# A change to a kernel

A Trainium2 kernel in raw Bass for eight cores. Each change is traced through the code before it is run; then its result is given, and at the end why.

## The inputs

From the reference program:

~~~python
D_MODEL = 1024
BATCH = 8
SEQ = 2048
DEPTH = 1
RET_HEADS = 4
RET_DK = 64
RET_DV = 128
RET_CHUNK = 128
RET_ROPE_BASE = 10000.0
SWA_HEADS = 8
SWA_KV_HEADS = 2
SWA_HEAD_DIM = 64
SWA_GROUP = SWA_HEADS // SWA_KV_HEADS
WINDOW = 128
SWA_BLOCK = WINDOW
NUM_BUCKETS = 32
MAX_DISTANCE = 128
RET_QK = RET_HEADS * RET_DK
RET_V = RET_HEADS * RET_DV
SWA_Q = SWA_HEADS * SWA_HEAD_DIM
SWA_KV = SWA_KV_HEADS * SWA_HEAD_DIM
D_MIX = RET_V + SWA_Q
SPLIT_SIZES = (RET_QK, RET_QK, RET_V, RET_V, SWA_Q, SWA_KV, SWA_KV, SWA_Q)
D_IN = sum(SPLIT_SIZES)
NORM_EPS = 1e-6
GN_EPS = 1e-5
NEG_INF = -1e30
def setup_inputs(seed: int = 0) -> dict:
    key = jax.random.key(seed)
    ks = jax.random.split(key, 9)
    f32 = jnp.float32
    x = jax.random.normal(ks[0], (BATCH, SEQ, D_MODEL), f32)
    norm_w = 1.0 + 0.02 * jax.random.normal(ks[1], (D_MODEL,), f32)
    w_in = jax.random.normal(ks[2], (D_MODEL, D_IN), f32) * D_MODEL ** -0.5
    ret_norm_w = 1.0 + 0.02 * jax.random.normal(ks[3], (RET_V,), f32)
    q_norm_w = 1.0 + 0.02 * jax.random.normal(ks[4], (SWA_HEAD_DIM,), f32)
    k_norm_w = 1.0 + 0.02 * jax.random.normal(ks[5], (SWA_HEAD_DIM,), f32)
    sinks = 0.5 * jax.random.normal(ks[6], (SWA_HEADS,), f32)
    rel_bias = 0.1 * jax.random.normal(ks[7], (NUM_BUCKETS, SWA_HEADS), f32)
    w_out = jax.random.normal(ks[8], (D_MIX, D_MODEL), f32) * D_MIX ** -0.5
    return {"x": x, "norm_w": norm_w, "w_in": w_in, "ret_norm_w": ret_norm_w,
            "q_norm_w": q_norm_w, "k_norm_w": k_norm_w, "sinks": sinks,
            "rel_bias": rel_bias, "w_out": w_out}
~~~

## The kernel

This version passes the check below. Parts that the changes do not touch are left out, as marked.

~~~python
import math
from contextlib import ExitStack
import numpy as np
import concourse.bass as bass
import concourse.mybir as mybir
from concourse.bass_utils import run_bass_kernel_spmd
F32 = mybir.dt.float32
BF16 = mybir.dt.bfloat16
AF = mybir.ActivationFunctionType
ALU = mybir.AluOpType
AX = mybir.AxisListType
D_MODEL = 1024
SEQ = 2048
NT = SEQ // 128
D_IN = 2816
# ... lines 16 to 18 left out
C_QK, C_V, C_RG, C_SQ, C_SKV, C_SG = 0, 512, 1024, 1536, 2048, 2304
LEAD = 4
NXS = 4
# ... lines 22 to 36 stand in the diff
    return sum(p[4] // 2 for p in PIECES[:n + 1])
def pieces_of(matrix, c0):
    return [n for n, p in enumerate(PIECES) if p[0] == matrix and p[1] == c0]
# ... lines 40 to 70 left out
def build_nc():
# ... lines 72 to 75 left out
    win_d = din("w_in", [D_MODEL, D_IN])
    wout_d = din("w_out", [D_MODEL, D_MODEL])
# ... lines 78 to 81 left out
    with ExitStack() as es:
        def sb(name, shape, dt=F32):
            return es.enter_context(nc.sbuf_tensor("s_" + name, list(shape), dt))
        def sem(name):
            return es.enter_context(nc.semaphore(name))
        def sems(text):
            return [sem(name) for name in text.split()]
        w_in_bf = sb("w_in_bf", [128, 8, D_IN], BF16)
        w_out_bf = sb("w_out_bf", [128, 8, D_MODEL], BF16)
        par = sb("par", [128, P_N])
# ... lines 92 to 100 left out
        EBc = sb("EBc", [128, 8, 128])
        EBp = sb("EBp", [128, 8, 128])
        st = [sb(f"st{i}", [128, D_MODEL]) for i in range(4)]
        xs = [sb(f"xs{i}", [128, D_MODEL]) for i in range(NXS)]
        xr = [sb(f"xr{i}", [128, D_MODEL]) for i in range(NXR)]
        rt = [sb(f"rt{i}", [128, 512]) for i in range(4)]
        ss = [sb(f"ss{i}", [128, 4]) for i in range(2)]
        xn = [sb(f"xn{i}", [128, D_MODEL], BF16) for i in range(2)]
# ... lines 109 to 133 left out
        bank = [es.enter_context(nc.psum_tensor(f"p_b{i}", [128, 512], F32)) for i in range(8)]
        def bank_bf(i):
            return bank[i][:, :].bitcast(BF16)
        Tst = par[:, P_RB:P_RB + 256].rearrange("p (a e) -> p a e", a=2)
        wslot = [st[0], st[1], st[2], st[3], xr[0], xr[1], xr[2], Pff, gates, ys]
# ... lines 139 to 152 stand in the diff
            return P_V[f] if f < LEAD else B_V
        def b_sq(f):
            return P_SQ[f] if f < LEAD else B_SQ
        def b_skv(f):
            return P_SKV[f] if f < LEAD else B_SKV
        dx = [sem(f"x_in{i}") for i in range(NXS)]
        dxr = [sem(f"x_again{i}") for i in range(NXR)]
        drt = [sem(f"rope_in{i}") for i in range(4)]
        dw = [sem(f"weights_in{i}") for i in range(10)]
        d_xT = [sem(f"xT_in{i}") for i in range(2)]
        d_qkT = [sem(f"qkT_in{i}") for i in range(2)]
        d_qnT = [sem(f"qnT_in{i}") for i in range(2)]
        d_mTr, d_mTs = sems("mT_ret mT_swa")
        d_par, d_ohb = sems("par_in ohb_in")
        d_out = [sem(f"out{i}") for i in range(2 * NXR)]
# ... lines 168 to 176 stand in the diff
            "dve_ag dve_y dve_den dve_rec dve_ms dve_ot dve_qkw dve_mt dve_kwq dve_EBc dve_EBp dve_cast")
        g_set, g_xn, g_qkr, g_p, g_mr, g_gs, g_cast = sems(
            "pool_set pool_xn pool_qkr pool_P pool_mr pool_gs pool_cast")
        def rot_view(table):
            return table.rearrange("p (h d) -> p h d", h=8).unsqueeze(2).to_broadcast([128, 8, 2, 32])
# ... lines 182 to 191 stand in the diff
            else:
                engine.wait_ge(d_qkT[t % 2], 16 * ((t - LEAD) // 2 + 1))
        def wait_qnT(engine, t):
            if t < LEAD:
                engine.wait_ge(a_qnT, t + 1)
            else:
                engine.wait_ge(d_qnT[t % 2], 16 * ((t - LEAD) // 2 + 1))
        def cast_operands(n, k):
            matrix, c0, cols, first, _ = PIECES[n]
            c = first + k
            out = (w_out_bf if matrix else w_in_bf)[:, c, c0:c0 + cols]
            scale = P_RW if matrix else P_NW
            return out, wslot[piece_slot(n)][:, k * cols:(k + 1) * cols], par[:, scale + c:scale + c + 1]
# ... lines 205 to 211 stand in the diff
                    last = max(n for n in range(len(PIECES)) if piece_slot(n) == 4 + t)
                    sp.wait_ge(v_cast, casts_done(last))
                    sp.wait_ge(g_cast, casts_done(last))
                else:
                    sp.wait_ge(d_out[2 * (t % NXR)], 16 * (t // NXR))
                    sp.wait_ge(d_out[2 * (t % NXR) + 1], 16 * (t // NXR))
                sp.dma_start(out=xr[t % NXR][:, :], in_=x_d[t * 128:(t + 1) * 128, :]).then_inc(dxr[t % NXR], 16)
            def load_rot(t):
# ... lines 220 to 241 stand in the diff
            def turn_qk(f):
                sp.wait_ge(g_qkr, 2 * f + 2)
                if f > LEAD:
                    sp.wait_ge(p_pr, f - LEAD)
                sp.dma_start_transpose(out=qkT[f % 5][:, :, :], in_=qkr[f % 5][:, :]).then_inc(d_qkT[f % 2], 16)
            def turn_qn(f):
                sp.wait_ge(v_qn, f + 1)
                sp.wait_ge(v_kn, 2 * f + 2)
                if f > LEAD + 1:
                    sp.wait_ge(p_s, n_scores(f - LEAD))
                sp.dma_start_transpose(out=qknT[f % 6][:, :, :], in_=qkn[f % 2][:, :]).then_inc(d_qnT[f % 2], 16)
            def turn_ret(t):
                sp.wait_ge(g_mr, t + 1)
                if t > 1:
                    sp.wait_ge(p_o, 2 * t - 2)
                sp.dma_start_transpose(out=mT[t % 2][:, 0:4, :], in_=mixed[:, 0:512]).then_inc(d_mTr, 16)
            def turn_swa(t):
                sp.wait_ge(v_ms, 2 * t + 2)
                if t > 1:
                    sp.wait_ge(p_o, 2 * t - 2)
                sp.dma_start_transpose(out=mT[t % 2][:, 4:8, :], in_=mixed[:, 512:1024]).then_inc(d_mTs, 16)
            load_x(0)
# ... lines 264 to 290 stand in the diff
                    turn_swa(t - 1)
                if t + 7 < NT:
                    load_x(t + 7)
                if t + 6 < NT:
                    load_rot(t + 6)
# ... lines 296 to 299 left out
                if f + 2 < NT:
                    turn_x(f + 2)
                if t > 0:
                    store(t - 1, 0)
# ... lines 304 to 309 stand in the diff
            store(NT - 1, 0)
            store(NT - 1, 1)
            for i in range(2 * NXR):
# ... lines 313 to 324 stand in the diff
            def project(t, out, c0, n, done):
                wait_xT(pe, t)
                for c in range(8):
                    if t == 0:
                        last = [m for m in pieces_of(0, c0) if PIECES[m][3] <= c][-1]
                        half = PIECES[last][4] // 2
                        k = c - PIECES[last][3]
                        if k < half:
                            pe.wait_ge(v_cast, casts_done(last) - half + k + 1)
                        if k >= half:
                            pe.wait_ge(g_cast, casts_done(last) - half + k - half + 1)
                    ins = pe.matmul(out[:, 0:n], xT[t % NXT][:, c, :], w_in_bf[:, c, c0:c0 + n],
# ... lines 337 to 396 stand in the diff
            def transpose_qn(f):
                pe.wait_ge(v_qn, f + 1)
                pe.wait_ge(v_kn, 2 * f + 2)
                for p in range(5):
                    ins = pe.transpose(T_QN[f][:, p * 128:(p + 1) * 128], qkn[f % 2][:, p * 128:(p + 1) * 128], ident[:, :])
                ins.then_inc(p_tqn, 1)
# ... lines 403 to 405 left out
                          qknT[t % 6][lo:lo + 64, 0:4, :].rearrange("p h i -> p (h i)"),
                          start=True, stop=True).then_inc(p_s, 1)
# ... lines 408 to 416 stand in the diff
                    pe.wait_ge(v_ot, 2 * t - 2)
                for g in range(2):
# ... lines 419 to 430 left out
                                    start=True, stop=True)
                ins.then_inc(p_ps, 1)
# ... lines 433 to 439 stand in the diff
                    ins = pe.matmul(B_KV[:, p * 256:(p + 1) * 256], qkr[t % 5][:, 256 + p * 128:256 + (p + 1) * 128],
                                    vb[t % 5][:, p * 256:(p + 1) * 256], start=True, stop=True)
# ... lines 442 to 455 left out
            def attend(t):
                pe.wait_ge(g_p, n_scores(t + 1))
                if t + 1 < NT:
# ... lines 459 to 465 stand in the diff
                    for hg in range(4):
                        ins = pe.matmul(out[:, hg, :], Pbf[2 * g][:, hg * 128:(hg + 1) * 128], vext[t % 6][:, g, :],
# ... lines 468 to 472 left out
            def out_proj(t, hf):
# ... lines 474 to 481 left out
                for c in range(8):
                    if t == 0:
                        last = [m for m in pieces_of(1, hf * 512) if PIECES[m][3] <= c][-1]
                        if c % 2 == 0:
                            pe.wait_ge(v_cast, casts_done(last))
                        if c % 2 == 1:
                            pe.wait_ge(g_cast, casts_done(last))
# ... lines 489 to 500 left out
                if i % 64 == 63:
                    ins.then_inc(p_e, 1)
# ... lines 503 to 535 stand in the diff
                ret_scores(t)
                if f < NT:
                    proj_sq(f)
# ... lines 539 to 541 left out
                if f < NT:
                    proj_skv(f)
# ... lines 544 to 548 left out
            out_proj(NT - 1, 0)
            out_proj(NT - 1, 1)
# ... lines 551 to 559 stand in the diff
                act.wait_ge(a_sum, t + 1)
                if t == 0:
                    act.wait_ge(v_set, 2)
                act.activation(ss[t % 2][:, 1:2], ss[t % 2][:, 0:1], AF.Ln, bias=eps6[:, 0:1],
# ... lines 564 to 569 stand in the diff
                act.activation(EBp[:, :, half * 64:(half + 1) * 64].rearrange("p h i -> p i h"),
                               B_E[half][:, :].rearrange("p (i h) -> p i h", h=8), AF.Exp,
                               bias=mtmp[:, 5:6], scale=1.0).then_inc(a_e, 1)
            def copy_v(f):
                act.wait_ge(p_v, f + 1)
                if f > LEAD:
                    act.wait_ge(p_pr, f - LEAD)
                act.activation(vb[f % 5][:, :], b_v(f)[:, :], AF.Copy).then_inc(a_vb, 1)
            def square_q(f):
                act.wait_ge(p_sq, f + 1)
                if f > 0:
                    act.wait_ge(v_redq, f)
                act.activation(sqj[:, 0:512], b_sq(f)[:, :], AF.Square).then_inc(a_sqq, 1)
            def square_k(f):
                act.wait_ge(p_skv, f + 1)
                if f > 0:
                    act.wait_ge(v_redk, f)
                act.activation(sqj[:, 512:640], b_skv(f)[:, 0:128], AF.Square).then_inc(a_sqk, 1)
            def copy_sv(f):
                if f == 0:
                    act.wait_ge(g_set, 8)
                if f > 5:
                    act.wait_ge(p_pv, 2 * (f - 4))
                act.activation(vext[f % 6][:, :, 0:64], b_skv(f)[:, 128:256].rearrange("p (g d) -> p g d", g=2),
                               AF.Copy).then_inc(a_vx, 1)
            def qk_norm(f):
                act.wait_ge(v_redq, f + 1)
                act.wait_ge(v_redk, f + 1)
                act.activation(ssq[f % 5][:, 10:20], ssq[f % 5][:, 0:10], AF.Ln, bias=eps6[:, 0:1],
                               scale=1.0 / 64).then_inc(a_lnq, 1)
                act.wait_ge(a_lnq, f + 1)
                if f > 4:
                    act.wait_ge(v_kn, 2 * f - 8)
                act.activation(ssq[f % 5][:, 20:30], ssq[f % 5][:, 10:20], AF.Exp, scale=-0.5).then_inc(a_rq, 1)
            def copy_qkT(f):
                act.wait_ge(p_tqk, f + 1)
                act.activation(qkT[f][:, :, :], T_QK[f][:, 0:512].rearrange("p (a t) -> p a t", a=4),
                               AF.Copy).then_inc(a_qkT, 1)
            def copy_qnT(f):
                act.wait_ge(p_tqn, f + 1)
                act.activation(qknT[f][:, :, :], T_QN[f][:, 0:640].rearrange("p (a t) -> p a t", a=5),
                               AF.Copy).then_inc(a_qnT, 1)
# ... lines 612 to 621 left out
            def exps(t, which):
                for g in range(2):
# ... lines 624 to 627 left out
                    act.activation(Pf[n % 2], (B_SP if which else B_SC)[g][:, :], AF.Exp, bias=mtmp[:, 6:7],
                                   scale=1.0).then_inc(a_p, 1)
            def gn_norm(t):
                act.wait_ge(v_ag, t + 1)
                b = bmv[t % 2]
                act.activation(b[:, 8:12], b[:, 0:8].rearrange("p (h s) -> p h s", s=2)[:, :, 1], AF.Ln,
                               bias=eps5[:, 0:1], scale=1.0).then_inc(a_lng, 1)
                act.wait_ge(a_lng, t + 1)
                if t > 1:
# ... lines 637 to 666 stand in the diff
                if f < NT:
# ... lines 668 to 673 stand in the diff
                    square_q(f)
                    square_k(f)
                    copy_sv(f)
                gn_norm(t)
                if f < NT:
                    qk_norm(f)
                gate_ret(t)
                gate_swa(t)
        def dve_program(dve):
            def cast(n):
                half = PIECES[n][4] // 2
                dve.wait_ge(dw[piece_slot(n)], 16 * slot_turn(n))
                for k in range(half):
                    out, landed, scale = cast_operands(n, k)
                    dve.tensor_scalar(out, landed, scale, None, ALU.mult, ALU.bypass).then_inc(v_cast, 1)
            def copy_xT(t):
                dve.wait_ge(p_x, t + 1)
                for hf in range(2):
                    dve.tensor_copy(xT[t][:, hf * 4:(hf + 1) * 4, :],
                                    T_X[t][:, hf * 512:(hf + 1) * 512].rearrange("p (c t) -> p c t", c=4)).then_inc(v_xT, 1)
            def rotate(f):
                dve.wait_ge(p_qk, f + 1)
                dve.wait_ge(drt[f % 4], 16 * (f // 4 + 1))
                if f > 0:
                    dve.wait_ge(g_qkr, 2 * f)
                dve.tensor_tensor(halves(t1), halves(b_qk(f)), rot_view(rt[f % 4][:, 0:256]), ALU.mult)
                dve.tensor_tensor(halves(t2), halves(b_qk(f)), rot_view(rt[f % 4][:, 256:512]), ALU.mult).then_inc(v_rot, 1)
            def sum_k(f):
                dve.wait_ge(a_sqk, f + 1)
                if f > 4:
                    dve.wait_ge(a_lnq, f - 4)
                dve.tensor_reduce(ssq[f % 5][:, 8:10], sqj[:, 512:640].rearrange("p (h d) -> p h d", h=2), AX.X,
                                  ALU.add).then_inc(v_redk, 1)
            def sum_q(f):
                dve.wait_ge(a_sqq, f + 1)
                if f > 4:
                    dve.wait_ge(a_lnq, f - 4)
                dve.tensor_reduce(ssq[f % 5][:, 0:8], sqj[:, 0:512].rearrange("p (h d) -> p h d", h=8), AX.X,
                                  ALU.add).then_inc(v_redq, 1)
            def scale_qk(f):
                dve.wait_ge(a_rq, f + 1)
                if 1 < f < LEAD + 2:
                    dve.wait_ge(p_tqn, f - 1)
                if f >= LEAD + 2:
                    wait_qnT(dve, f - 2)
                rrq = ssq[f % 5][:, 20:28].rearrange("p (g h) -> p h g", g=2).unsqueeze(3).to_broadcast([128, 4, 2, 64])
                dve.tensor_tensor(qkn[f % 2][:, 0:512].rearrange("p (h g d) -> p h g d", h=4, g=2),
                                  b_sq(f)[:, :].rearrange("p (g h d) -> p h g d", g=2, h=4), rrq, ALU.mult).then_inc(v_qn, 1)
                if f == 0:
                    dve.wait_ge(v_kwq, 2)
                for g in range(2):
                    dve.scalar_tensor_tensor(qkn[f % 2][:, 512 + g * 64:512 + (g + 1) * 64], b_skv(f)[:, g * 64:(g + 1) * 64],
                                             ssq[f % 5][:, 28 + g:29 + g], kwq_bc[:, g * 64:(g + 1) * 64],
                                             ALU.mult, ALU.mult).then_inc(v_kn, 1)
# ... lines 728 to 776 left out
            def denominators(t, g):
                dve.wait_ge(p_pv, 2 * t + g + 1)
                if t == 0:
                    dve.wait_ge(a_es, 1)
# ... lines 781 to 788 left out
            def mix_swa(t, g):
# ... lines 790 to 793 left out
                dve.tensor_tensor(mixed[:, 512 + g * 256:512 + (g + 1) * 256].rearrange("p (h d) -> p h d", h=4),
                                  out[:, :, 0:64], gs2[:, g * 256:(g + 1) * 256].rearrange("p (h d) -> p h d", h=4),
                                  ALU.mult).then_inc(v_ms, 1)
# ... lines 797 to 808 left out
            dve.tensor_tensor(res, rb, rb3[:, :], ALU.subtract).then_inc(v_rbm, 1)
# ... lines 810 to 812 left out
            dve.tensor_tensor(res, res, rbm[:, :], ALU.subtract).then_inc(v_rbm, 1)
# ... lines 814 to 817 left out
            dve.tensor_copy(ident[:, :], par[:, P_ID:P_ID + 128]).then_inc(v_ident, 1)
            qkw = t2[:, 0:64]
            dve.tensor_tensor(qkw, par[:, P_QW:P_QW + 64], par[:, P_KW:P_KW + 64], ALU.mult).then_inc(v_qkw, 1)
            dve.wait_ge(v_qkw, 1)
            dve.tensor_reduce(mtmp[:, 0:1], qkw, AX.X, ALU.max, apply_absolute_value=True).then_inc(v_mt, 1)
            dve.tensor_reduce(mtmp[:, 1:2], par[:, P_SK:P_SK + 8], AX.X, ALU.max).then_inc(v_mt, 1)
            dve.tensor_reduce(mtmp[:, 2:3], par[:, P_RB:P_RB + 256], AX.X, ALU.max).then_inc(v_mt, 1)
            for g in range(2):
                dve.tensor_scalar(kwq_bc[:, g * 64:(g + 1) * 64], qkw, 0.125, None, ALU.mult,
                                  ALU.bypass).then_inc(v_kwq, 1)
            dve.wait_ge(v_mt, 3)
            dve.tensor_scalar(mtmp[:, 5:6], mtmp[:, 2:3], -1.0, None, ALU.mult, ALU.bypass)
            dve.scalar_tensor_tensor(mtmp[:, 3:4], mtmp[:, 0:1], 8.0, mtmp[:, 2:3], ALU.mult, ALU.add).then_inc(v_mt, 1)
# ... lines 831 to 834 left out
            dve.tensor_tensor(mtmp[:, 6:7], mtmp[:, 2:3], mtmp[:, 4:5], ALU.subtract).then_inc(v_mt, 1)
            dve.wait_ge(v_mt, 6)
# ... lines 837 to 884 stand in the diff
                f = t + LEAD
                if f < NT:
                    rotate(f)
                if t == 0:
                    cast(sg[0])
# ... lines 890 to 897 stand in the diff
                if t + 1 < NT:
                    state_bf(t)
                if f < NT:
                    sum_q(f)
                    sum_k(f)
                normalize(t)
                if t > 0:
                    residual(t - 1, 0)
# ... lines 906 to 913 stand in the diff
                denominators(t, 1)
# ... lines 915 to 922 stand in the diff
            def cast(n):
                half = PIECES[n][4] // 2
                pool.wait_ge(dw[piece_slot(n)], 16 * slot_turn(n))
                for k in range(half, 2 * half):
                    out, landed, scale = cast_operands(n, k)
                    pool.tensor_scalar(out, landed, scale, 1.0, ALU.mult, ALU.mult).then_inc(g_cast, 1)
            def scale_x(t):
                pool.wait_ge(a_rs, t + 1)
                pool.tensor_scalar(xn[t % 2][:, :], xs[t % NXS][:, :], ss[t % 2][:, 2:3], 1.0, ALU.mult,
                                   ALU.mult).then_inc(g_xn, 1)
            def rotate(f):
                pool.wait_ge(v_rot, f + 1)
                if f > LEAD:
                    pool.wait_ge(p_kv, f - LEAD)
                a, b, o = halves(t1), halves(t2), halves(qkr[f % 5])
                pool.tensor_tensor(o[:, :, 0, :], a[:, :, 0, :], b[:, :, 1, :], ALU.subtract).then_inc(g_qkr, 1)
                pool.tensor_tensor(o[:, :, 1, :], a[:, :, 1, :], b[:, :, 0, :], ALU.add).then_inc(g_qkr, 1)
            def weigh_scores(t, which):
                EB = EBp if which else EBc
                if t == 0:
                    pool.wait_ge(v_ebc, 1)
                if t == 1 and which:
                    pool.wait_ge(v_ebp, 1)
                if t > 0:
                    pool.wait_ge(p_pv, 2 * t)
                for g in range(2):
                    n = n_scores(t) + 2 * which + g
                    pool.wait_ge(a_p, n + 1)
                    pool.tensor_tensor(Pbf[2 * g + which][:, :], Pf[n % 2],
                                       EB[:, g * 4:(g + 1) * 4, :].rearrange("p h i -> p (h i)"),
                                       ALU.mult).then_inc(g_p, 1)
            def mix_ret(t):
# ... lines 955 to 958 left out
                pool.tensor_tensor(mixed[:, 0:512], ybuf, gate_r, ALU.mult).then_inc(g_mr, 1)
            def gate_den(t, g):
# ... lines 961 to 964 left out
                pool.tensor_tensor(gs2[:, g * 256:(g + 1) * 256].rearrange("p (h d) -> p h d", h=4),
                                   gate_s[:, g * 256:(g + 1) * 256].rearrange("p (h d) -> p h d", h=4),
                                   den[t % 2][:, 8 + g * 4:8 + (g + 1) * 4].unsqueeze(2).to_broadcast([128, 4, 64]),
                                   ALU.mult).then_inc(g_gs, 1)
# ... lines 969 to 971 left out
                pool.memset(vext[i][:, :, :], 1.0).then_inc(g_set, 1)
# ... lines 973 to 1023 stand in the diff
            block.scalar(act_program)
# ... lines 1025 to 1029 left out
def kernel(x, norm_w, w_in, ret_norm_w, q_norm_w, k_norm_w, sinks, rel_bias, w_out):
# ... lines 1031 to 1036 left out
    par = np.concatenate([
        f(norm_w).reshape(8, 128).T, f(ret_norm_w).reshape(4, 128).T, np.ones((128, 4), np.float32),
        row(q_norm_w), row(k_norm_w), row(sinks), row(rel_bias), _CONSTS["ident"], _CONSTS["maskc"]], axis=1)
    shared = {
        "w_in": f(w_in), "w_out": f(w_out), "par": np.ascontiguousarray(par), "rope": _CONSTS["rope"],
# ... lines 1042 to 1047 left out
~~~

## The check

Each version is built for the chip and then run in the instruction-level simulator with its race detector on. The run must end, and the outputs must be finite and agree with the reference within bounds. A version can fail by a data race, a semaphore race, a deadlock, NaN or inf, wrong values, a read of memory that it has not written, or a refusal by the build. The simulator fills memory that was never written with NaN and refuses most reads of bytes that still belong to an earlier tile.

## Change 1, to the kernel above

~~~diff
--- before.py
+++ after.py
@@ -22,15 +22,15 @@
 NXR = 3
 NXT = 7
 P_NW, P_RW, P_QW, P_KW, P_SK, P_RB, P_ID, P_MC, P_N = 0, 8, 16, 80, 144, 152, 408, 536, 664
-W_FRONT = [(0, c0, 512, c, 2) for c0 in (C_QK, C_V, C_SQ) for c in (0, 2, 4, 6)]
-W_FRONT += [(0, C_SKV, 256, c, 4) for c in (0, 4)]
+W_FRONT = [(0, C_SQ, 512, c, 2) for c in (0, 2, 4, 6)] + [(0, C_SKV, 256, c, 4) for c in (0, 4)]
+W_FRONT += [(0, c0, 512, c, 2) for c0 in (C_QK, C_V) for c in (0, 2, 4, 6)]
 W_GATES = [(0, c0, 512, c, 2) for c0 in (C_RG, C_SG) for c in (0, 2, 4, 6)]
 W_OUT = [(1, c0, 512, c, 2) for c0 in (0, 512) for c in (0, 2, 4, 6)]
 PIECES = W_FRONT + W_GATES + W_OUT
 N_FRONT = len(W_FRONT)
-LATE_SLOTS = (0, 1, 2, 3, 5, 6)
+LATE_SLOTS = (4, 5, 6, 0, 1, 2, 3, 4, 5, 6, 0, 1, 2, 3, 0, 1)
 def piece_slot(n):
-    return n % 10 if n < N_FRONT else LATE_SLOTS[(n - N_FRONT) % 6]
+    return n % 10 if n < N_FRONT else LATE_SLOTS[n - N_FRONT]
 def slot_turn(n):
     return sum(piece_slot(m) == piece_slot(n) for m in range(n + 1))
 def casts_done(n):
@@ -139,14 +139,13 @@
         B_QK, B_V, B_SQ, B_SKV, B_RG, B_SG = bank[0], bank[1], bank[0], bank[1], bank[2], bank[3]
         B_SC, B_SP, B_PS = [bank[6], bank[4]], [bank[5], bank[7]], [bank[6], bank[4]]
         B_KV, B_PR, B_O, B_PV = bank[5], bank[4], [bank[7], bank[6]], [bank[5], bank[7]]
-        P_QK = [bank[0], bank[1], bank[2], bank[7]]
-        P_V = [bank[5], bank[6], bank[0], bank[1]]
-        P_SQ = [bank[2], bank[5], bank[6], bank[7]]
-        P_SKV = [bank[0], bank[1], bank[4], bank[3]]
+        P_SQ = [bank[0], bank[1], bank[2], bank[7]]
+        P_SKV = [bank[5], bank[6], bank[3], bank[4]]
+        P_QK, P_V = P_SKV, P_SQ
         B_E = [bank[5], bank[6]]
-        T_X = [bank_bf(i) for i in (3, 4, 3, 4, 0)]
-        T_QK = [bank_bf(i) for i in (3, 4, 3, 4)]
-        T_QN = [bank_bf(i) for i in (2, 5, 6, 7)]
+        T_X = [bank_bf(i) for i in (3, 4, 3, 4, 5, 7)]
+        T_QN = [bank_bf(i) for i in (0, 1, 2, 7)]
+        T_QK = [bank_bf(i) for i in (5, 6, 3, 4)]
         def b_qk(f):
             return P_QK[f] if f < LEAD else B_QK
         def b_v(f):
@@ -168,9 +167,9 @@
         (p_e, p_x, p_qk, p_v, p_sq, p_skv, p_tqk, p_rg, p_sg, p_tqn, p_s, p_ps, p_kv, p_pr, p_pv, p_o) = sems(
             "pe_bias pe_xT pe_qk pe_v pe_sq pe_skv pe_qkT pe_rg pe_sg pe_qnT pe_s pe_ps pe_kv pe_pr pe_pv pe_o")
         (a_sum, a_ln, a_rs, a_vb, a_sqq, a_sqk, a_vx, a_lnq, a_rq, a_qkT, a_gr, a_gs, a_qnT, a_p, a_lng, a_gn,
-         a_e, a_es) = sems(
+         a_e, a_es, a_xn) = sems(
             "act_sum act_ln act_rs act_vb act_sqq act_sqk act_vext act_lnq act_rq act_qkT act_gr act_gs act_qnT "
-            "act_P act_lng act_gn act_E act_esink")
+            "act_P act_lng act_gn act_E act_esink act_xn")
         (v_set, v_ident, v_oh, v_rb, v_rbm, v_xT, v_rot, v_redq, v_redk, v_qn, v_kn, v_sT, v_T, v_Tb, v_bn, v_ag, v_y, v_den,
          v_rec, v_ms, v_ot, v_qkw, v_mt, v_kwq, v_ebc, v_ebp, v_cast) = sems(
             "dve_set dve_ident dve_oh dve_rb dve_rbm dve_xT dve_rot dve_redq dve_redk dve_qn dve_kn dve_sT dve_T dve_Tb dve_bn "
@@ -182,10 +181,15 @@
         def halves(tile):
             return tile[:, :].rearrange("p (h f d) -> p h f d", h=8, f=2)
         def wait_xT(engine, t):
-            if t <= LEAD:
+            if t < LEAD + 2:
                 engine.wait_ge(v_xT, 2 * t + 2)
             else:
-                engine.wait_ge(d_xT[t % 2], 16 * ((t - LEAD - 1) // 2 + 1))
+                engine.wait_ge(d_xT[t % 2], 16 * ((t - LEAD - 2) // 2 + 1))
+        def wait_xn(engine, t):
+            if t < LEAD + 2:
+                engine.wait_ge(a_xn, t + 1)
+            else:
+                engine.wait_ge(g_xn, t - LEAD - 1)
         def wait_qkT(engine, t):
             if t < LEAD:
                 engine.wait_ge(a_qkT, t + 1)
@@ -205,7 +209,7 @@
         def sp_program(sp):
             def load_x(t):
                 if t >= NXS:
-                    sp.wait_ge(g_xn, t - NXS + 1)
+                    wait_xn(sp, t - NXS)
                 sp.dma_start(out=xs[t % NXS][:, :], in_=x_d[t * 128:(t + 1) * 128, :]).then_inc(dx[t % NXS], 16)
             def load_xr(t):
                 if t < NXR:
@@ -220,22 +224,24 @@
                 if t >= 4:
                     sp.wait_ge(v_rot, t - 3)
                 sp.dma_start(out=rt[t % 4][:, :], in_=rope_d[t * 128:(t + 1) * 128, :]).then_inc(drt[t % 4], 16)
+            def load_piece(n):
+                matrix, c0, cols, first, chunks = PIECES[n]
+                before = [m for m in range(n) if piece_slot(m) == piece_slot(n)]
+                if before:
+                    sp.wait_ge(v_cast, casts_done(before[-1]))
+                    sp.wait_ge(g_cast, casts_done(before[-1]))
+                src = (wout_d if matrix else win_d).rearrange("(c p) n -> p c n", p=128)
+                sp.dma_start(out=wslot[piece_slot(n)][:, :].rearrange("p (c n) -> p c n", c=chunks),
+                             in_=src[:, first:first + chunks, c0:c0 + cols]).then_inc(dw[piece_slot(n)], 16)
             def load_w(matrix, c0):
                 for n in pieces_of(matrix, c0):
-                    _, _, cols, first, chunks = PIECES[n]
-                    before = [m for m in range(n) if piece_slot(m) == piece_slot(n)]
-                    if before:
-                        sp.wait_ge(v_cast, casts_done(before[-1]))
-                        sp.wait_ge(g_cast, casts_done(before[-1]))
-                    src = (wout_d if matrix else win_d).rearrange("(c p) n -> p c n", p=128)
-                    sp.dma_start(out=wslot[piece_slot(n)][:, :].rearrange("p (c n) -> p c n", c=chunks),
-                                 in_=src[:, first:first + chunks, c0:c0 + cols]).then_inc(dw[piece_slot(n)], 16)
+                    load_piece(n)
             def store(t, hf):
                 sp.wait_ge(v_ot, 2 * t + hf + 1)
                 sp.dma_start(out=out_d[t * 128:(t + 1) * 128, hf * 512:(hf + 1) * 512],
                              in_=xr[t % NXR][:, hf * 512:(hf + 1) * 512]).then_inc(d_out[2 * (t % NXR) + hf], 16)
             def turn_x(t):
-                sp.wait_ge(g_xn, t + 1)
+                wait_xn(sp, t)
                 if t >= NXT:
                     sp.wait_ge(p_sg, t - NXT + 1)
                 sp.dma_start_transpose(out=xT[t % NXT][:, :, :], in_=xn[t % 2][:, :]).then_inc(d_xT[t % 2], 16)
@@ -264,27 +270,31 @@
             sp.dma_start(out=t1[0:96, 0:264], in_=ohb_d).then_inc(d_ohb, 16)
             sp.dma_start(out=par[:, :], in_=par_d).then_inc(d_par, 16)
             load_x(1)
+            sq, out1 = pieces_of(0, C_SQ), pieces_of(1, 512)
+            load_piece(sq[0])
+            load_piece(sq[1])
+            load_x(2)
+            load_piece(sq[2])
+            load_piece(sq[3])
+            load_x(3)
+            load_w(0, C_SKV)
+            load_rot(0)
+            load_rot(1)
             load_w(0, C_QK)
-            load_rot(0)
-            load_x(2)
-            load_rot(1)
-            load_x(3)
-            load_w(0, C_V)
             load_rot(2)
             load_rot(3)
-            load_w(0, C_SQ)
-            load_w(0, C_SKV)
+            load_w(0, C_V)
             load_x(4)
-            load_rot(4)
             load_w(0, C_RG)
             load_x(5)
             load_w(0, C_SG)
-            turn_x(LEAD + 1)
+            load_rot(4)
             load_x(6)
             load_w(1, 0)
             load_xr(0)
             load_rot(5)
-            load_w(1, 512)
+            load_piece(out1[0])
+            load_piece(out1[1])
             for t in range(NT):
                 f = t + LEAD
                 if t > 0:
@@ -304,6 +314,9 @@
                 turn_ret(t)
                 if f < NT:
                     turn_qn(f)
+                if t == 0:
+                    load_piece(out1[2])
+                    load_piece(out1[3])
                 if t > 0:
                     store(t - 1, 1)
             turn_swa(NT - 1)
@@ -313,12 +326,13 @@
                 sp.wait_ge(d_out[i], 16 * len(range(i // 2, NT, NXR)))
         def pe_program(pe):
             def transpose_x(t):
-                pe.wait_ge(g_xn, t + 1)
+                pe.wait_ge(a_xn, t + 1)
                 if t == 2 or t == 3:
                     pe.wait_ge(v_xT, 2 * (t - 1))
                 if t == LEAD:
-                    pe.wait_ge(v_kn, 2)
-                    pe.wait_ge(a_vx, 1)
+                    pe.wait_ge(a_qkT, 1)
+                if t == LEAD + 1:
+                    pe.wait_ge(a_vb, LEAD)
                 for c in range(8):
                     ins = pe.transpose(T_X[t][:, c * 128:(c + 1) * 128], xn[t % 2][:, c * 128:(c + 1) * 128], ident[:, :])
                 ins.then_inc(p_x, 1)
@@ -337,60 +351,47 @@
                                     start=c == 0, stop=c == 7)
                 ins.then_inc(done, 1)
             def proj_qk(f):
+                if f < LEAD:
+                    pe.wait_ge(v_kn, 2 * f + 2)
+                    pe.wait_ge(a_vx, f + 1)
+                if f == LEAD:
+                    pe.wait_ge(a_vb, 1)
                 if f > LEAD:
                     pe.wait_ge(v_qn, f)
                 project(f, b_qk(f), C_QK, 512, p_qk)
             def proj_v(f):
-                if f < 2:
-                    pe.wait_ge(a_e, 2)
-                if f == 2 or f == 3:
-                    pe.wait_ge(v_rot, f - 1)
+                if f < LEAD:
+                    pe.wait_ge(a_qnT, f + 1)
                 if f == LEAD:
-                    pe.wait_ge(v_kn, 4)
-                    pe.wait_ge(a_vx, 2)
+                    pe.wait_ge(a_vb, 2)
                 if f > LEAD:
                     pe.wait_ge(v_kn, 2 * f)
                     pe.wait_ge(a_vx, f)
                 project(f, b_v(f), C_V, 512, p_v)
             def proj_sq(f):
-                if f == 0:
-                    pe.wait_ge(v_rot, 3)
-                if f == 1 or f == 2:
-                    pe.wait_ge(a_vb, f)
-                if f == 3:
-                    pe.wait_ge(v_rot, 4)
                 if f >= LEAD:
                     pe.wait_ge(v_rot, f + 1)
                 project(f, b_sq(f), C_SQ, 512, p_sq)
             def proj_skv(f):
-                if f == 0 or f == 1:
-                    pe.wait_ge(a_vb, f + 3)
-                if f == 2:
-                    pe.wait_ge(a_qkT, 4)
-                if f == 3:
-                    pe.wait_ge(a_qkT, 3)
+                if f < 2:
+                    pe.wait_ge(a_e, 2)
                 if f >= LEAD:
                     pe.wait_ge(a_vb, f + 1)
                 project(f, b_skv(f), C_SKV, 256, p_skv)
             def proj_rg(t):
                 if t == 0:
-                    pe.wait_ge(a_qnT, 1)
+                    pe.wait_ge(a_vb, 3)
                 if t > 0:
                     pe.wait_ge(a_gr, t)
                 project(t, B_RG, C_RG, 512, p_rg)
             def proj_sg(t):
                 if t == 0:
-                    pe.wait_ge(v_kn, 2 * LEAD)
-                    pe.wait_ge(a_vx, LEAD)
+                    pe.wait_ge(a_qkT, 3)
                 if t > 0:
                     pe.wait_ge(a_gs, t)
                 project(t, B_SG, C_SG, 512, p_sg)
             def transpose_qk(f):
                 pe.wait_ge(g_qkr, 2 * f + 2)
-                if f == 0 or f == 1:
-                    pe.wait_ge(v_xT, 2 * (f + 3))
-                if f == 2 or f == 3:
-                    pe.wait_ge(a_qkT, f - 1)
                 for p in range(4):
                     ins = pe.transpose(T_QK[f][:, p * 128:(p + 1) * 128], qkr[f % 5][:, p * 128:(p + 1) * 128], ident[:, :])
                 ins.then_inc(p_tqk, 1)
@@ -408,9 +409,7 @@
             def scores_cur(t):
                 wait_qnT(pe, t)
                 if t == 0:
-                    pe.wait_ge(a_qnT, 3)
-                    pe.wait_ge(v_kn, 6)
-                    pe.wait_ge(a_vx, 3)
+                    pe.wait_ge(a_qkT, LEAD)
                 if t > 0:
                     pe.wait_ge(v_y, t)
                 if t > 1:
@@ -433,7 +432,7 @@
             def ret_state(t):
                 pe.wait_ge(a_vb, t + 1)
                 if t == 0:
-                    pe.wait_ge(a_qnT, 2)
+                    pe.wait_ge(v_xT, 2 * LEAD + 2)
                 if t > 0:
                     pe.wait_ge(a_p, n_scores(t) + 3)
                 for p in range(2):
@@ -459,7 +458,7 @@
                     pe.wait_ge(v_T, 2 * t + 2)
                 for g in range(2):
                     if g == 1 and t == 0:
-                        pe.wait_ge(a_qnT, LEAD)
+                        pe.wait_ge(v_xT, 2 * LEAD + 4)
                     if g == 1 and t > 0:
                         pe.wait_ge(v_ot, 2 * t - 1)
                     out = B_PV[g][:, 0:260].rearrange("p (h e) -> p h e", h=4)
@@ -503,33 +502,37 @@
             pe.wait_ge(v_ident, 1)
             transpose_x(0)
             transpose_x(1)
-            proj_qk(0)
-            proj_qk(1)
+            proj_sq(0)
+            proj_sq(1)
             transpose_x(2)
-            proj_qk(2)
+            proj_sq(2)
             transpose_x(3)
-            proj_qk(3)
+            proj_skv(0)
+            proj_skv(1)
+            proj_skv(2)
+            proj_sq(3)
+            proj_skv(3)
             for f in range(LEAD):
-                proj_v(f)
-                transpose_qk(f)
-            for f in range(LEAD):
-                proj_sq(f)
-            for f in range(LEAD):
-                proj_skv(f)
-            transpose_qn(0)
+                transpose_qn(f)
+                proj_qk(f)
+            transpose_qk(0)
+            transpose_qk(1)
+            proj_v(0)
+            transpose_qk(2)
+            proj_v(1)
+            transpose_qk(3)
+            proj_v(2)
+            proj_v(3)
             transpose_x(LEAD)
             for t in range(NT):
                 f = t + LEAD
                 if f < NT:
                     proj_qk(f)
-                if t == 0:
-                    transpose_qn(1)
-                    transpose_qn(2)
                 scores_cur(t)
                 if f < NT:
                     proj_v(f)
                 if t == 0:
-                    transpose_qn(3)
+                    transpose_x(LEAD + 1)
                 if t > 0:
                     scores_prev(t)
                 proj_rg(t)
@@ -551,9 +554,9 @@
         def act_program(act):
             def norm_stat(t):
                 act.wait_ge(dx[t % NXS], 16 * (t // NXS + 1))
-                if 1 < t < LEAD + 3:
+                if 1 < t < LEAD + 4:
                     act.wait_ge(p_x, t - 1)
-                if t >= LEAD + 3:
+                if t >= LEAD + 4:
                     wait_xT(act, t - 2)
                 act.activation(xn[t % 2][:, :], xs[t % NXS][:, :], AF.Square,
                                accum_out=ss[t % 2][:, 0:1]).then_inc(a_sum, 1)
@@ -564,6 +567,9 @@
                                scale=1.0 / D_MODEL).then_inc(a_ln, 1)
                 act.wait_ge(a_ln, t + 1)
                 act.activation(ss[t % 2][:, 2:3], ss[t % 2][:, 1:2], AF.Exp, scale=-0.5).then_inc(a_rs, 1)
+            def scale_x(t):
+                act.wait_ge(a_rs, t + 1)
+                act.activation(xn[t % 2][:, :], xs[t % NXS][:, :], AF.Copy, scale=ss[t % 2][:, 2:3]).then_inc(a_xn, 1)
             def bias_exp(half):
                 act.wait_ge(p_e, half + 1)
                 act.wait_ge(v_mt, 7)
@@ -637,30 +643,46 @@
                     act.wait_ge(v_y, t - 1)
                 act.activation(b[:, 12:16], b[:, 8:12], AF.Exp, scale=-0.5).then_inc(a_gn, 1)
             norm_stat(0)
+            scale_x(0)
             norm_stat(1)
+            scale_x(1)
             act.wait_ge(v_mt, 7)
             act.activation(esink[:, :], par[:, P_SK:P_SK + 8], AF.Exp, bias=mtmp[:, 4:5], scale=1.0).then_inc(a_es, 1)
             bias_exp(0)
             bias_exp(1)
             norm_stat(2)
+            scale_x(2)
+            square_q(0)
             norm_stat(3)
-            for f in range(LEAD):
-                copy_v(f)
-                copy_qkT(f)
-            for f in range(LEAD):
-                square_q(f)
-            norm_stat(4)
+            scale_x(3)
+            square_q(1)
+            square_q(2)
             square_k(0)
             copy_sv(0)
-            for f in range(LEAD):
-                qk_norm(f)
-                if f + 1 < LEAD:
-                    square_k(f + 1)
-                    copy_sv(f + 1)
-                if f > 0:
-                    copy_qnT(f - 1)
-            norm_stat(5)
-            copy_qnT(3)
+            square_k(1)
+            copy_sv(1)
+            qk_norm(0)
+            square_k(2)
+            copy_sv(2)
+            qk_norm(1)
+            square_q(3)
+            square_k(3)
+            copy_sv(3)
+            qk_norm(2)
+            copy_qnT(0)
+            qk_norm(3)
+            for f in range(1, LEAD):
+                copy_qnT(f)
+            copy_qkT(0)
+            copy_qkT(1)
+            copy_v(0)
+            copy_qkT(2)
+            copy_v(1)
+            norm_stat(4)
+            scale_x(4)
+            copy_qkT(3)
+            copy_v(2)
+            copy_v(3)
             for t in range(NT):
                 f = t + LEAD
                 exps(t, 0)
@@ -668,6 +690,9 @@
                     copy_v(f)
                 if t > 0:
                     exps(t, 1)
+                if t == 0:
+                    norm_stat(LEAD + 1)
+                    scale_x(LEAD + 1)
                 if f + 2 < NT:
                     norm_stat(f + 2)
                 if f < NT:
@@ -837,48 +862,49 @@
             dve.tensor_scalar(mtmp[:, 4:5], mtmp[:, 4:5], -1.0, None, ALU.mult, ALU.bypass).then_inc(v_mt, 1)
             qk, v_, sq, skv = pieces_of(0, C_QK), pieces_of(0, C_V), pieces_of(0, C_SQ), pieces_of(0, C_SKV)
             rg, sg = pieces_of(0, C_RG), pieces_of(0, C_SG)
+            out0, out1 = pieces_of(1, 0), pieces_of(1, 512)
             copy_xT(0)
+            cast(sq[0])
+            copy_xT(1)
+            cast(sq[1])
+            dve.wait_ge(a_e, 2)
+            dve.tensor_tensor(EBc[:, :, :], EBp[:, :, :],
+                              par[:, P_MC:P_MC + 128].unsqueeze(1).to_broadcast([128, 8, 128]), ALU.mult).then_inc(v_ebc, 1)
+            cast(sq[2])
+            dve.wait_ge(v_ebc, 1)
+            dve.tensor_tensor(EBp[:, :, :], EBp[:, :, :], EBc[:, :, :], ALU.subtract).then_inc(v_ebp, 1)
+            cast(sq[3])
+            copy_xT(2)
+            sum_q(0)
+            cast(skv[0])
+            sum_q(1)
+            cast(skv[1])
+            copy_xT(3)
+            sum_q(2)
+            sum_k(0)
+            scale_qk(0)
+            sum_k(1)
             cast(qk[0])
-            copy_xT(1)
+            scale_qk(1)
+            sum_k(2)
+            sum_q(3)
             cast(qk[1])
+            scale_qk(2)
+            sum_k(3)
             cast(qk[2])
+            scale_qk(3)
             cast(qk[3])
             rotate(0)
             rotate(1)
-            copy_xT(2)
             cast(v_[0])
+            rotate(2)
             cast(v_[1])
-            copy_xT(3)
-            rotate(2)
+            rotate(3)
             cast(v_[2])
             cast(v_[3])
-            rotate(3)
-            cast(sq[0])
-            dve.wait_ge(a_e, 2)
-            dve.tensor_tensor(EBc[:, :, :], EBp[:, :, :],
-                              par[:, P_MC:P_MC + 128].unsqueeze(1).to_broadcast([128, 8, 128]), ALU.mult).then_inc(v_ebc, 1)
-            cast(sq[1])
-            dve.wait_ge(v_ebc, 1)
-            dve.tensor_tensor(EBp[:, :, :], EBp[:, :, :], EBc[:, :, :], ALU.subtract).then_inc(v_ebp, 1)
-            cast(sq[2])
-            cast(sq[3])
-            cast(skv[0])
-            sum_q(0)
-            cast(skv[1])
-            sum_q(1)
-            sum_q(2)
-            sum_q(3)
-            sum_k(0)
-            scale_qk(0)
-            sum_k(1)
-            scale_qk(1)
+            cast(rg[0])
             copy_xT(LEAD)
-            cast(rg[0])
-            sum_k(2)
-            scale_qk(2)
             cast(rg[1])
-            sum_k(3)
-            scale_qk(3)
             cast(rg[2])
             cast(rg[3])
             for t in range(NT):
@@ -890,8 +916,12 @@
                     cast(sg[1])
                 mask_ret(t)
                 if t == 0:
+                    copy_xT(LEAD + 1)
                     cast(sg[2])
                     cast(sg[3])
+                if t == 1:
+                    for n in out1:
+                        cast(n)
                 if t + 1 < NT:
                     update_state(t)
                 stats(t)
@@ -906,8 +936,8 @@
                 if f < NT:
                     scale_qk(f)
                 if t == 0:
-                    for n in pieces_of(1, 0):
-                        cast(n)
+                    cast(out0[0])
+                    cast(out0[1])
                 if t > 0:
                     residual(t - 1, 1)
                 denominators(t, 0)
@@ -915,8 +945,8 @@
                 mix_swa(t, 0)
                 mix_swa(t, 1)
                 if t == 0:
-                    for n in pieces_of(1, 512):
-                        cast(n)
+                    cast(out0[2])
+                    cast(out0[3])
             residual(NT - 1, 0)
             residual(NT - 1, 1)
         def pool_program(pool):
@@ -973,51 +1003,41 @@
             pool.wait_ge(d_par, 16)
             qk, v_, sq, skv = pieces_of(0, C_QK), pieces_of(0, C_V), pieces_of(0, C_SQ), pieces_of(0, C_SKV)
             rg, sg = pieces_of(0, C_RG), pieces_of(0, C_SG)
-            scale_x(0)
-            cast(qk[0])
-            scale_x(1)
-            cast(qk[1])
-            cast(qk[2])
-            cast(qk[3])
+            for n in sq + skv + qk:
+                cast(n)
             rotate(0)
+            cast(v_[0])
             rotate(1)
-            scale_x(2)
-            cast(v_[0])
-            scale_x(3)
             cast(v_[1])
+            rotate(2)
             cast(v_[2])
-            rotate(2)
+            rotate(3)
             cast(v_[3])
-            rotate(3)
-            for n in sq + skv:
-                cast(n)
-            scale_x(4)
             for n in rg:
                 cast(n)
-            scale_x(5)
             for t in range(NT):
                 f = t + LEAD
-                if t == 0:
-                    for n in sg[0:2]:
+                weigh_scores(t, 0)
+                if t == 0:
+                    cast(sg[0])
+                    cast(sg[1])
+                if f < NT:
+                    rotate(f)
+                if t == 0:
+                    cast(sg[2])
+                    cast(sg[3])
+                if t > 0:
+                    weigh_scores(t, 1)
+                if t == 1:
+                    for n in pieces_of(1, 512):
                         cast(n)
-                weigh_scores(t, 0)
-                if f < NT:
-                    rotate(f)
-                if t == 0:
-                    for n in sg[2:4]:
-                        cast(n)
-                if t > 0:
-                    weigh_scores(t, 1)
                 if f + 2 < NT:
                     scale_x(f + 2)
-                if t == 0:
-                    for n in pieces_of(1, 0):
-                        cast(n)
                 mix_ret(t)
                 gate_den(t, 0)
                 gate_den(t, 1)
                 if t == 0:
-                    for n in pieces_of(1, 512):
+                    for n in pieces_of(1, 0):
                         cast(n)
         with nc.Block() as block:
             block.tensor(pe_program)
~~~

### Trace

1. The hunks, in order.
   - PIECES and LATE_SLOTS: weight order is now sq, skv, qk, v, then gates, then w_out, with new slots for late pieces.
   - Bank tables P_SQ, P_SKV, P_QK, P_V, T_X (six entries), T_QN, T_QK.
   - New semaphore a_xn; wait_xT shifts its limit to LEAD + 2; new wait_xn.
   - SP: load_x and turn_x use wait_xn; load_piece is split out; preload order changes; two w_out pieces move into t == 0.
   - PE: start-up waits of transpose_x, the projections, transpose_qk, scores_cur, ret_state and attend; start-up order is now sq, skv, then qn/qk interleaved, then v; transpose_x(5) is new, in the loop.
   - ACT: scale_x for tiles 0 to 5, new start-up order.
   - DVE: new start-up order of casts, sums, scale_qk and rotate; w_out casts move.
   - Pool: scale_x for early tiles goes away, casts are reordered.

2. Piece numbers. sq is n = 0..3, skv 4..5, qk 6..9, v 10..13, rg 14..17, sg 18..21, out0 22..25, out1 26..29. Halves are 1, except 2 for skv. casts_done(3) = 4, casts_done(5) = 8, casts_done(9) = 12, casts_done(13) = 16. Does each engine cast in piece order, as a cumulative count needs? DVE runs sq, skv, qk, v, rg, sg, out0, out1; Pool runs the same order. The counts agree with the pieces.

3. Slot reuse. Front slots are n % 10, so v takes slots 0..3 after sq. Late: rg 4,5,6,0; sg 1,2,3,4; out0 5,6,0,1; out1 2,3,0,1. Does a load overwrite an uncast piece? load_piece waits v_cast and g_cast for `before[-1]`; out1[2] (n = 28, slot 0) waits for n = 24. load_xr(0) waits for n = 21, the last on slot 4. These are ordered.

4. Banks at start-up. x0 and x2 use bank 3, x1 and x3 bank 4. proj_sq(0..3) use 0, 1, 2, 7. proj_skv(0), (1) use 5, 6 and wait `a_e, 2` because B_E was there. proj_skv(2) in bank 3 follows T_X[2]: project's wait_xT asks v_xT 6, which is copy_xT(2). proj_skv(3) in bank 4 asks v_xT 8. transpose_qn(f) overwrites P_SQ[f] after v_qn f + 1, and square_q's read lies before it through v_redq and a_rq. proj_qk(f) overwrites P_SKV[f] after v_kn 2f + 2 and a_vx f + 1. proj_v(f) overwrites T_QN[f] after a_qnT f + 1. No bank conflict appears here.

5. Banks entering the loop. transpose_x(4) in bank 5 waits a_qkT 1; transpose_x(5) in bank 7 waits a_vb 4; proj_qk(4) bank 0 waits a_vb 1; proj_v(4) bank 1 a_vb 2; proj_rg(0) bank 2 a_vb 3; proj_sg(0) bank 3 a_qkT 3; scores_cur(0) banks 6 and 4 a_qkT 4; ret_state(0) bank 5 v_xT 10; attend bank 7 v_xT 12. Each names the last reader.

6. xn handover. norm_stat(t) for t up to 7 waits p_x t - 1, so xn[t % 2] has been read; norm_stat(8) waits wait_xT(6), d_xT[0] at 16. Tile 6 is the first scaled by Pool: g_xn becomes 1, and wait_xn(6) asks 6 - 4 - 1 = 1. The new ACT operand is a [128,1] scale on a Copy, which the Trainium skill allows as a per-partition pointer operand. The counts close.

7. DVE start-up against ACT and PE, by hand. copy_xT(2) needs p_x 3; PE reaches transpose_x(2) after proj_sq(0), (1), which need v_cast 4; DVE has cast sq[0..3] by then. sum_q(1) needs a_sqq 2, after ACT's scale_x(3), which needs p_x 2 only. scale_qk(0) needs a_rq 1; ACT first does square_k(1), needing v_redk 1 from sum_k(0), already done. scale_qk(1) needs a_rq 2, which needs v_redk 2 from sum_k(1), done. sum_q(3) needs proj_sq(3), which needs v_xT 8 from copy_xT(3), done. All advance.

8. scale_qk(2). `if 1 < f < LEAD + 2: dve.wait_ge(p_tqn, f - 1)` asks p_tqn 1. PE runs proj_sq(3), proj_skv(3), then transpose_qn(0), which needs v_qn 1 and v_kn 2, both met. p_tqn reaches 1 and scale_qk(2) goes through. DVE then does sum_k(3) and cast(qk[2]).

9. scale_qk(3). It asks p_tqn 2, so transpose_qn(1) must have run. Can PE get there? The new PE loop is `for f in range(LEAD): transpose_qn(f)` then `proj_qk(f)`, so proj_qk(0) stands between transpose_qn(0) and transpose_qn(1). proj_qk(0) calls project with t = 0 and c0 = C_QK. At c = 6, `last` is piece 9, half = 1, k = 0, and the line `pe.wait_ge(v_cast, casts_done(last) - half + k + 1)` asks v_cast 12 - 1 + 0 + 1 = 12.

10. The value of v_cast at that point. DVE's order is `cast(qk[2])`, `scale_qk(3)`, `cast(qk[3])`. Before scale_qk(3), casts are sq 4, skv 4, qk[0..2] 3, giving 11. The twelfth is cast(qk[3]), behind scale_qk(3) in the same DVE stream. Could Pool supply it? Pool's cast increments g_cast only. Could p_tqn come from elsewhere? Only transpose_qn increments it, once per call. So DVE waits for transpose_qn(1), PE waits at chunk 6 of proj_qk(0) for v_cast 12, and neither moves. Both streams are straight-line waits, so timing does not matter.

11. Remaining places. The SP wait on n = 24 in t == 0 would rest on Pool's and DVE's end of t = 0, which does not need later SP work in the printed lines; lines 296 to 299 are left out. out_proj(0, 1) needs the out1 casts made in t == 1; its place is left out too. Neither is reached.

12. Weighing. Banks, slots and xn ordering hold where printed. The cycle DVE scale_qk(3), PE proj_qk(0), DVE cast(qk[3]) is certain on every schedule, and it stands in start-up before any output is stored. The forecast is a deadlock.

Verdict before the run: it deadlocks (chance of passing: 3 in 100).

### Result

The version deadlocked.

~~~text
DeadlockException: Deadlock detected!
simulate(): machine quiescent with 5 timeline(s) still parked — deadlock:
  Core 0: DVE waits for PE, PE waits for DVE.
  Core 0: DVE is stuck at I-3228 (EventSemaphore, just before kernel.py:745): pe_qnT (Sem146) is 1 and must be >= 2. PE I-337 (Matmult, kernel.py:402) would add 1, but comes 10 instructions after I-327, where PE is stuck; 2 more instructions would add to it.
  Core 0: PE is stuck at I-327 (EventSemaphore, just before kernel.py:350): dve_cast (Sem198) is 11 and must be >= 12. DVE I-3233 (TensorScalarPtr, kernel.py:713) would add 1, but comes 5 instructions after I-3228, where DVE is stuck; 20 more instructions would add to it.
  Core 0: PL is stuck at I-4384 (EventSemaphore, just before kernel.py:968): dve_rot (Sem178) is 0 and must be >= 1. DVE I-3237 (TensorTensor, kernel.py:725) would add 1, but comes 9 instructions after I-3228, where DVE is stuck; 15 more instructions would add to it.
  Core 0: ACT is stuck at I-2461 (EventSemaphore, just before kernel.py:616): pe_qnT (Sem146) is 1 and must be >= 2. PE I-337 (Matmult, kernel.py:402) would add 1, but comes 10 instructions after I-327, where PE is stuck; 2 more instructions would add to it.
  Core 0: SP is stuck at I-4893 (EventSemaphore, just before kernel.py:234): dve_cast (Sem198) is 11 and must be >= 13. DVE I-3233 (TensorScalarPtr, kernel.py:713) would add 1, but comes 5 instructions after I-3228, where DVE is stuck; 20 more instructions would add to it.
~~~

## Trying a fix

Steps 9 and 10 found this fault. DVE is stuck at pe_qnT 1 of 2 in `scale_qk(3)`, and PE at dve_cast 11 of 12 in `proj_qk(0)`. The missing increment is `cast(qk[3])`, which must precede `scale_qk(3)` in the DVE stream.

~~~diff
--- before.py
+++ after.py
@@ -893,6 +893,6 @@
             sum_k(3)
             cast(qk[2])
+            cast(qk[3])
             scale_qk(3)
-            cast(qk[3])
             rotate(0)
             rotate(1)
~~~

With the twelfth cast first, PE completes `proj_qk(0)` and `transpose_qn(1)`, so p_tqn reaches 2 and `scale_qk(3)` runs. Cast order and totals stay the same, and SP loads piece 9 without needing `scale_qk(3)`. The remaining risk is a fault hidden behind this one: the out1 casts at t == 1 and `load_xr` rest partly on left-out lines, though the printed counts and bank waits close. A pass is likelier than not. Chance of passing: 84 in 100.

The patched version passed the check.

The pass confirms that the cycle is gone and that no second fault lay behind it in the simulator; the patched version was not run on a chip. The patch cures the fault by order alone, with no wait added or dropped. It gives up only the place of `scale_qk(3)` ahead of the last qk cast. PE's order around `proj_qk(0)` is another place where the code allows a mend.

## Why change 1 failed

The deciding rule comes from the code: a wait stops its engine's stream, so two streams block for good when each missing increment stands behind the other's wait. Before the change, all four qk casts preceded every `scale_qk`, and no projection of tile 0 that still awaited a cast stood ahead of `transpose_qn(1)`. A chip would hang as well, since the semaphores are real and the order is fixed.

The trace in hindsight. Steps 9 and 10 decided it, and both hold.

Step 11 rested on lines left out and said so. The deadlock settled nothing about the banks or `xn` behind the point where the engines stopped. The patched version, which differs from the failing one only in where DVE casts piece 9, ran to the end, so it supports steps 4 to 6 and step 11 in the simulator.

To carry over. When start-up work is reordered on several engines, list for each wait the increment that meets it and its place in the other engine's stream; a projection of tile 0 that also waits for weight casts can stand between two transposes that the casting engine needs.
